# A change to a kernel

A Trainium2 kernel in Tile for eight cores. Each change is traced through the code before it is run; then its result is given, and at the end why.

## The inputs

From the reference program:

~~~python
D_MODEL = 1024
BATCH = 1
SEQ = 512
DEPTH = 1
ML_HEADS = 4
ML_HEAD_DIM = 128
ML_WIDTH = ML_HEADS * ML_HEAD_DIM
ML_CHUNK = 64
CONV_WIDTH = 4
AT_HEADS = 8
AT_HEAD_DIM = 64
AT_WIDTH = AT_HEADS * AT_HEAD_DIM
MIX_WIDTH = ML_WIDTH + AT_WIDTH
MOBA_BLOCK = 256
MOBA_TOPK = 3
MOBA_QCHUNK = 64
EPS = 1e-6
PROJ_SIZES = (2 * ML_WIDTH, ML_WIDTH, ML_WIDTH, ML_WIDTH, ML_HEADS, ML_HEADS, AT_WIDTH, AT_WIDTH, AT_WIDTH, AT_WIDTH)
PROJ_WIDTH = 4 * ML_WIDTH + ML_WIDTH + 2 * ML_HEADS + 4 * AT_WIDTH
kernel_name = 'hybrid_mlstm_moba_alibi'
_drawn_inputs = setup_float32
def setup_float32(seed: int = 0) -> dict:
    key = jax.random.key(0)
    ks = jax.random.split(key, 12)
    f32 = jnp.float32
    x = jax.random.normal(ks[0], (BATCH, SEQ, D_MODEL), f32)
    norm_w = 1.0 + 0.05 * jax.random.normal(ks[1], (DEPTH, D_MODEL), f32)
    w_in = jax.random.normal(ks[2], (DEPTH, D_MODEL, PROJ_WIDTH), f32) * D_MODEL ** -0.5
    b_igate = 0.1 * jax.random.normal(ks[3], (DEPTH, ML_HEADS), f32)
    b_fgate = jnp.linspace(3.0, 6.0, ML_HEADS, dtype=f32)[None, :] + 0.1 * jax.random.normal(ks[4], (DEPTH, ML_HEADS), f32)
    conv_w = jax.random.normal(ks[5], (DEPTH, CONV_WIDTH, 2 * ML_WIDTH), f32) * CONV_WIDTH ** -0.5
    conv_b = 0.02 * jax.random.normal(ks[6], (DEPTH, 2 * ML_WIDTH), f32)
    mlstm_norm_w = 1.0 + 0.05 * jax.random.normal(ks[7], (DEPTH, ML_WIDTH), f32)
    q_norm_w = 1.0 + 0.05 * jax.random.normal(ks[8], (DEPTH, AT_HEAD_DIM), f32)
    k_norm_w = 1.0 + 0.05 * jax.random.normal(ks[9], (DEPTH, AT_HEAD_DIM), f32)
    w_out = jax.random.normal(ks[10], (DEPTH, MIX_WIDTH, D_MODEL), f32) * MIX_WIDTH ** -0.5
    return {'x': x, 'norm_w': norm_w, 'w_in': w_in, 'b_igate': b_igate, 'b_fgate': b_fgate,
            'conv_w': conv_w, 'conv_b': conv_b, 'mlstm_norm_w': mlstm_norm_w,
            'q_norm_w': q_norm_w, 'k_norm_w': k_norm_w, 'w_out': w_out}
def setup_float32(seed=0):
    import zlib
    import numpy as np
    out = dict(_drawn_inputs(seed))
    spreads = {}
    factors = {'b_igate': 200.0, 'conv_b': 7.187, 'mlstm_norm_w': 3.007, 'q_norm_w': 8.0, 'k_norm_w': 8.0}
    for name, (base, spread) in spreads.items():
        noise = np.random.default_rng([zlib.crc32(name.encode()), seed]).standard_normal(out[name].shape)
        drawn = base * np.exp(spread * noise) if base else spread * noise
        out[name] = __import__('jax').numpy.asarray(drawn.astype(out[name].dtype))
    for name, factor in factors.items():
        out[name] = (out[name] * factor).astype(out[name].dtype)
    return out
def setup_inputs():
    return {k: jnp.asarray(v).astype(jnp.bfloat16) for k, v in setup_float32(0).items()}
~~~

## The kernel

This version passes the check below.

~~~python
import concourse.bass as bass
from concourse import mybir
BF = mybir.dt.bfloat16
F32 = mybir.dt.float32
OP = mybir.AluOpType
AF = mybir.ActivationFunctionType
ET = mybir.EngineType
NEG = -1e30
EPS = 1e-6
LNEXP = "natural_log_exp_and_others"
EXPTANH = "exp_and_others"
def input_shard_spec():
    return {"w_out": (None, None, ("core_a", "core_b", "hbm"))}
def _bc(col, n):
    return col.unsqueeze(2).broadcast_to([128, col.shape[1], n])
class _Arm:
    def __init__(self, tc, sb, ps, C, ins, pid, emit):
        self.tc, self.nc, self.sb, self.psp, self.C, self.ins, self.pid, self.emit = tc, tc.nc, sb, ps, C, ins, pid, emit
    def ps(self, shape, dt, name):
        return self.psp.tile(shape, dt, name=name, tag="b", bufs=6)
    def t(self, shape, dt, name):
        return self.sb.tile(shape, dt, name=name)
    def warm(self, n, w=512):
        for _ in range(n):
            self.nc.tensor.matmul(self.C["pw"][:, 0:w], self.C["ones"][:], self.C["wz"][:, 0:w], start=True, stop=True)
    def cols(self, rows, n, name):
        nc = self.nc
        pv = self.ps([128, n], BF, "p" + name)
        nc.tensor.transpose(pv[:], rows[0:n, :], self.C["ident"][0:n, 0:n])
        c = self.t([128, n], F32, name)
        nc.vector.tensor_copy(c[:], pv[:])
        return c
    def front(self):
        nc, C, xt = self.nc, self.C, self.C["xt"]
        xT = self.xT = self.t([128, 8, 512], BF, "xT")
        ss = self.ss = self.t([128, 4], F32, "ss")
        ja = self.t([128, 1024], BF, "ja")
        jd = self.t([128, 1024], BF, "jd")
        self.warm(5)
        nw = self.cols(C["rows"], 8, "nwc")
        def square(i, eng):
            if eng == 0:
                nc.scalar.activation(ja[:], xt[:, i, :], AF.Square, accum_out=ss[:, i:i + 1])
            else:
                nc.vector.tensor_tensor_reduce(jd[:], xt[:, i, :], xt[:, i, :], 1.0, 0.0, OP.mult, OP.add, ss[:, i:i + 1])
        square(0, 0)
        square(1, 1)
        for hf in range(2):
            pts = [self.ps([128, 4, 256], BF, f"pt{hf}{b}") for b in range(2)]
            for u in range(2):
                for k in range(8):
                    nc.tensor.transpose(pts[k % 2][:, k // 2, u * 128:(u + 1) * 128], xt[:, 2 * hf + u, k * 128:(k + 1) * 128], C["ident"][:])
            for k in range(8):
                dst, src = xT[:, k, hf * 256:(hf + 1) * 256], pts[k % 2][:, k // 2, :]
                if k % 2 == 0:
                    nc.scalar.mul(dst, src, nw[:, k:k + 1])
                else:
                    nc.vector.tensor_scalar_mul(dst, src, nw[:, k:k + 1])
        self.warm(6)
        square(2, 0)
        square(3, 1)
        L = self.t([128, 4], F32, "L")
        rs = self.rs = self.t([128, 4], F32, "rs")
        nc.scalar.activation(L[:], ss[:], AF.Ln, bias=C["eps"][:], scale=1.0 / 1024)
        nc.scalar.activation(rs[:], L[:], AF.Exp, scale=-0.5)
    def halve(self):
        hrs = self.t([128, 4], F32, "hrs")
        self.nc.gpsimd.tensor_scalar_mul(hrs[:], self.rs[:], 0.5)
        return hrs
    def arm(self, sb, pid):
        self.sb, self.pid = sb, pid
        return self
    def proj_cm(self, w, name, mid=None, at=1):
        p = self.ps([128, 512], F32, name)
        for k in range(8):
            self.nc.tensor.matmul(p[:], w[:, k, :], self.xT[:, k, :], start=(k == 0), stop=(k == 7))
            if mid and k == at:
                mid()
        return p
    def proj_tm(self, w, i, n, name):
        p = self.ps([128, n], F32, name)
        for k in range(8):
            self.nc.tensor.matmul(p[:], self.xT[:, k, i * 128:(i + 1) * 128], w[:, k, :], start=(k == 0), stop=(k == 7))
        return p
    def finish(self, y, i, scale, eng):
        nc = self.nc
        pt = self.ps([128, 128], BF, "pty")
        nc.tensor.transpose(pt[:], y, self.C["ident"][:])
        dst = self.C["send"][:, i, :]
        if eng == 0:
            nc.scalar.mul(dst, pt[:], scale)
        else:
            nc.vector.tensor_scalar_mul(dst, pt[:], scale)
        self.emit(i)
def _mlstm(A, load_wout):
    tc, nc, C, ins, pid = A.tc, A.nc, A.C, A.ins, A.pid
    w_in = ins["w_in"]
    def sect(off):
        return w_in[0, :, bass.ds(pid * 128 + off, 128)].rearrange("(k p) c -> p k c", p=128)
    wv = A.t([128, 8, 136], BF, "wv")
    wq = A.t([128, 8, 128], BF, "wq")
    wk = A.t([128, 8, 128], BF, "wk")
    woz = A.t([128, 8, 256], BF, "woz")
    cb = A.t([1, 2, 128], BF, "cb")
    gb = A.t([128, 8], BF, "gb")
    rows = A.t([16, 128], BF, "rowsm")
    nc.sync.dma_start(out=wv[:, :, 128:136], in_=w_in[0, :, 2560:2568].rearrange("(k p) c -> p k c", p=128))
    nc.sync.dma_start(out=wv[:, :, 0:128], in_=sect(1024))
    nc.sync.dma_start(out=gb[:, 0:4], in_=ins["b_igate"][0:1, :].broadcast_to([128, 4]))
    nc.sync.dma_start(out=gb[:, 4:8], in_=ins["b_fgate"][0:1, :].broadcast_to([128, 4]))
    nc.sync.dma_start(out=rows[0:4, :], in_=ins["conv_w"][0, :, bass.ds(pid * 128, 128)])
    nc.sync.dma_start(out=rows[4:8, :], in_=ins["conv_w"][0, :, bass.ds(pid * 128 + 512, 128)])
    nc.sync.dma_start(out=wq[:], in_=sect(0))
    nc.sync.dma_start(out=rows[8:9, :], in_=ins["mlstm_norm_w"][0:1, bass.ds(pid * 128, 128)])
    nc.sync.dma_start(out=cb[:], in_=ins["conv_b"][0:1, :].rearrange("o (h c) -> o h c", h=2)[:, :, bass.ds(pid * 128, 128)])
    nc.sync.dma_start(out=wk[:], in_=sect(512))
    nc.sync.dma_start(out=woz[:, :, 0:128], in_=sect(1536))
    nc.sync.dma_start(out=woz[:, :, 128:256], in_=sect(2048))
    load_wout()
    ident, ones, identF, onesF, trilF, zer = (C[n] for n in ("ident", "ones", "identF", "onesF", "trilF", "zer"))
    idb = identF[:].unsqueeze(1).broadcast_to([128, 4, 128])
    vb = A.t([128, 4, 129], BF, "vb")
    nc.gpsimd.memset(vb[:, :, 128:129], 1.0)
    xps = [A.t([128, 516], BF, f"xp{n}") for n in range(2)]
    for n in range(2):
        nc.gpsimd.memset(xps[n][:, 0:4], 0.0)
    rs = A.rs
    hrs = A.halve()
    wq4 = A.t([128, 1], F32, "wq4")
    dg = A.t([128, 8, 128], BF, "dg")
    g = A.t([128, 2, 4], F32, "g")
    gbd = gb[:].rearrange("p (a b) -> p a b", a=2)[:, :, bass.ds(pid, 1)].rearrange("p a b -> p (a b)")
    for i in range(4):
        pv = A.proj_tm(wv, i, 136, "pvt")
        if i == 0:
            dgR = A.t([128, 4, 128], F32, "dgR")
            nc.vector.tensor_mul(dgR[:], idb, _bc(rs[:], 128))
        gd = pv[:, 128:136].rearrange("p (a b) -> p a b", a=2)[:, :, bass.ds(pid, 1)].rearrange("p a b -> p (a b)")
        nc.vector.scalar_tensor_tensor(g[:, :, i], gd, rs[:, i:i + 1], gbd, OP.mult, OP.add)
        nc.scalar.mul(vb[:, i, 0:128], pv[:, 0:128], rs[:, i:i + 1])
        if i == 3:
            cols = A.cols(rows, 9, "mc")
            for n in range(8):
                nc.gpsimd.tensor_scalar_mul(dg[:, n, :], ident[:], cols[:, n:n + 1])
            nc.gpsimd.tensor_scalar_mul(wq4[:], cols[:, 8:9], 0.25)
    gi, gf = g[:, 0, :], g[:, 1, :]
    nf = A.t([128, 4], F32, "nf")
    nc.vector.scalar_tensor_tensor(nf[:], gf, -1.0, gf, OP.mult, OP.max)
    nc.scalar.activation(nf[:], nf[:], AF.Exp, scale=-1.0)
    nc.scalar.activation(nf[:], nf[:], AF.Ln, bias=1.0)
    lf = A.t([128, 4], F32, "lf")
    nc.vector.scalar_tensor_tensor(lf[:], gf, 0.0, nf[:], OP.min, OP.subtract)
    lc = A.t([128, 4], F32, "lc")
    nc.vector.tensor_tensor_scan(lc[:], lf[:], zer[:, 0:4], 0.0, OP.add, OP.add)
    pR = A.ps([128, 512], F32, "pR")
    nc.tensor.matmul(pR[:], onesF[:], dgR[:].rearrange("p a b -> p (a b)"), start=True, stop=True)
    rsb = A.t([128, 512], F32, "rsb")
    nc.scalar.copy(rsb[:], pR[:])
    nc.scalar.preload_act_table_set(EXPTANH)
    bc = A.t([128, 4], F32, "bc")
    ac = A.t([128, 4], F32, "ac")
    dgA = A.t([128, 4, 128], F32, "dgA")
    def cumsum():
        pb = A.ps([128, 4], F32, "pb")
        nc.tensor.matmul(pb[:], trilF[:], lf[:], start=True, stop=False)
        nc.tensor.matmul(pb[:], onesF[:], lc[:], start=False, stop=True)
        nc.vector.tensor_copy(bc[:], pb[:])
        nc.vector.tensor_sub(ac[:], gi, bc[:])
        nc.vector.tensor_mul(dgA[:], idb, _bc(ac[:], 128))
    pq = A.proj_cm(wq, "pq", mid=cumsum)
    nc.vector.tensor_mul(xps[0][:, 4:516], pq[:], rsb[:])
    pA = A.ps([128, 512], F32, "pA")
    nc.tensor.matmul(pA[:], onesF[:], dgA[:].rearrange("p a b -> p (a b)"), start=True, stop=True)
    M = A.t([128, 512], F32, "M")
    nc.vector.tensor_tensor_scan(M[:], pA[:], zer[:], 0.0, OP.max, OP.max)
    pk = A.proj_cm(wk, "pk")
    W = [A.t([128, 512 - 128 * j], F32, f"W{j}") for j in range(4)]
    def weights(j):
        nc.scalar.activation(W[j][:], M[:, 128 * j:512], AF.Exp, bias=ac[:, j:j + 1], scale=-1.0)
        nc.gpsimd.affine_select(W[j][:, 0:128], W[j][:, 0:128], pattern=[[1, 128]], compare_op=OP.is_ge, fill=0.0, base=0, channel_multiplier=-1)
    def conv(n):
        pc = A.ps([128, 512], F32, f"pc{n}")
        nc.tensor.matmul(pc[:], cb[:, n, :], C["orow"][:], start=True, stop=False)
        for t in range(4):
            nc.tensor.matmul(pc[:], dg[:, 4 * n + t, :], xps[n][:, 1 + t:513 + t], start=False, stop=(t == 3))
        e = A.t([128, 512], F32, f"e{n}")
        nc.scalar.activation(e[:], pc[:], AF.Tanh, scale=0.5)
        s = A.t([128, 512], BF, f"s{n}")
        nc.vector.scalar_tensor_tensor(s[:], e[:], 1.0, pc[:], OP.add, OP.mult)
        return s
    weights(0)
    nc.vector.tensor_mul(xps[1][:, 4:516], pk[:], rsb[:])
    E = A.t([128, 4], F32, "E")
    mj = A.t([128, 128], F32, "mj")
    for i in range(4):
        nc.vector.tensor_tensor_reduce(mj[:], M[:, i * 128:(i + 1) * 128], identF[:], 1.0, 0.0, OP.mult, OP.add, E[:, i:i + 1])
    nc.vector.tensor_add(E[:], E[:], bc[:])
    qT = conv(0)
    nc.scalar.activation(E[:], E[:], AF.Exp, scale=-1.0)
    nc.gpsimd.tensor_scalar_min(E[:], E[:], 1e18)
    weights(1)
    kT = conv(1)
    weights(2)
    weights(3)
    th = A.t([128, 4, 256], F32, "th")
    zs = A.t([128, 4, 128], F32, "zs")
    hs = A.t([128, 4, 128], F32, "hs")
    def gates(i):
        p = A.proj_tm(woz, i, 256, "poz")
        nc.scalar.activation(th[:, i, :], p[:], AF.Tanh, scale=hrs[:, i:i + 1])
        nc.vector.scalar_tensor_tensor(zs[:, i, :], th[:, i, 128:256], 1.0, p[:, 128:256], OP.add, OP.mult)
        nc.gpsimd.tensor_scalar_mul(zs[:, i, :], zs[:, i, :], rs[:, i:i + 1])
    gates(0)
    gates(1)
    gates(2)
    P = []
    def score(j):
        n = 512 - 128 * j
        pS = A.ps([128, 512], F32, f"pS{j}")
        nc.tensor.matmul(pS[:, 0:n], kT[:, 128 * j:128 * j + 128], qT[:, 128 * j:512], start=True, stop=True)
        pj = A.t([128, n], BF, f"P{j}")
        nc.vector.scalar_tensor_tensor(pj[:], pS[:, 0:n], 0.25 * 128 ** -0.5, W[j][:], OP.mult, OP.mult)
        P.append(pj)
    for j in range(4):
        score(j)
    gates(3)
    nc.scalar.preload_act_table_set(LNEXP)
    pns = [A.ps([128, 2, 129], F32, f"pn{h}") for h in range(2)]
    for i in range(4):
        for j in range(i + 1):
            nc.tensor.matmul(pns[i // 2][:, i % 2, :], P[j][:, 128 * (i - j):128 * (i - j) + 128], vb[:, j, :], start=(j == 0), stop=(j == i))
    A.warm(8)
    def head(h):
        d = A.t([128, 2, 2], F32, f"dn{h}")
        s = A.t([128, 2], F32, f"s2{h}")
        sl = slice(2 * h, 2 * h + 2)
        den = pns[h][:, :, 128:129].rearrange("p a b -> p (a b)")
        nc.vector.scalar_tensor_tensor(hs[:, sl, :], th[:, sl, 0:128], 1.0, pns[h][:, :, 0:128], OP.add, OP.mult)
        for u in range(2):
            sq = A.t([128, 128], F32, f"sq{h}{u}")
            nc.scalar.activation(sq[:], hs[:, 2 * h + u, :], AF.Square, scale=512 ** -0.5, accum_out=s[:, u:u + 1])
        nc.vector.scalar_tensor_tensor(d[:, 0, :], den, -1.0, E[:, sl], OP.mult, OP.max)
        nc.vector.tensor_max(d[:, 0, :], d[:, 0, :], den)
        nc.vector.scalar_tensor_tensor(d[:, 1, :], d[:, 0, :], EPS, d[:, 0, :], OP.mult, OP.mult)
        return d, s
    def scale(h, d, s):
        nc.vector.tensor_add(d[:, 1, :], d[:, 1, :], s[:])
        rr = A.t([128, 2], F32, f"r{h}")
        nc.scalar.activation(rr[:], d[:, 1, :], AF.Ln)
        nc.scalar.activation(rr[:], rr[:], AF.Exp, scale=-0.5)
        return rr
    def out(h, r):
        ys = []
        for u in range(2):
            i = 2 * h + u
            y = A.t([128, 128], BF, f"y{i}")
            nc.vector.scalar_tensor_tensor(y[:], hs[:, i, :], r[:, u:u + 1], zs[:, i, :], OP.mult, OP.mult)
            ys.append(y)
        return ys
    h0 = head(0)
    r0 = scale(0, *h0)
    h1 = head(1)
    r1 = scale(1, *h1)
    y01 = out(0, r0)
    y23 = out(1, r1)
    for i, y in enumerate(y01 + y23):
        A.finish(y[:], i, wq4[:], 1 - i % 2)
def _attn(A, load_wout):
    tc, nc, C, ins, pid = A.tc, A.nc, A.C, A.ins, A.pid
    w_in = ins["w_in"]
    def sect(off):
        return w_in[0, :, bass.ds(pid * 128 + (off - 512), 128)].rearrange("(k p) c -> p k c", p=128)
    wt = {n: A.t([128, 8, 128], BF, "aw" + n) for n in "qk"}
    wvz = A.t([128, 8, 256], BF, "awvz")
    rows = A.t([2, 128], BF, "rowsa")
    nc.sync.dma_start(out=wt["q"][:], in_=sect(2568))
    nc.sync.dma_start(out=wt["k"][:], in_=sect(3080))
    for u in range(2):
        nc.sync.dma_start(out=rows[0:1, u * 64:u * 64 + 64], in_=ins["q_norm_w"][0:1, :])
        nc.sync.dma_start(out=rows[1:2, u * 64:u * 64 + 64], in_=ins["k_norm_w"][0:1, :])
    nc.sync.dma_start(out=wvz[:, :, 0:128], in_=sect(3592))
    nc.sync.dma_start(out=wvz[:, :, 128:256], in_=sect(4104))
    load_wout()
    ident, ones = C["ident"], C["ones"]
    slope = A.t([128, 8], F32, "slope")
    for hd in range(8):
        nc.gpsimd.memset(slope[:, hd:hd + 1], 2.0 ** -(hd + 1))
    sl = slope[:, bass.ds(pid * 2 - 8, 2)]
    half = A.t([128, 2], F32, "half")
    nc.gpsimd.memset(half[:], 0.0)
    nc.gpsimd.memset(half[0:64, 0:1], 1.0)
    nc.gpsimd.memset(half[64:128, 1:2], 1.0)
    blk = A.t([128, 128], BF, "blk")
    nc.gpsimd.memset(blk[:], 0.0)
    nc.gpsimd.memset(blk[0:64, 0:64], 1.0 / 64)
    nc.gpsimd.memset(blk[64:128, 64:128], 1.0 / 64)
    va = A.t([128, 4, 2, 65], BF, "va")
    nc.gpsimd.memset(va[:, :, :, 64:65], 1.0)
    kr = A.t([128, 512], F32, "kr")
    nc.gpsimd.iota(kr[:], pattern=[[1, 512]], base=0, channel_multiplier=0, allow_small_or_imprecise_dtypes=True)
    kc = A.t([128, 4], F32, "kc")
    nc.gpsimd.iota(kc[:], pattern=[[128, 4]], base=0, channel_multiplier=1, allow_small_or_imprecise_dtypes=True)
    sls = A.t([128, 2], F32, "sls")
    nc.gpsimd.tensor_copy(sls[:], sl)
    al, bk = [], []
    for hd in range(2):
        a = A.t([128, 512], F32, f"al{hd}")
        nc.gpsimd.tensor_scalar_mul(a[:], kr[:], sls[:, hd:hd + 1])
        al.append(a)
        b = A.t([128, 4], F32, f"bk{hd}")
        nc.gpsimd.tensor_scalar_mul(b[:], kc[:], sls[:, hd:hd + 1])
        bk.append(b)
    rs = A.rs
    hrs = A.halve()
    em = A.t([128, 4], F32, "em")
    nc.vector.tensor_scalar(em[:], A.ss[:], EPS / 1024, EPS * EPS, OP.mult, OP.add)
    dE = A.t([128, 4, 128], BF, "dE")
    for i in range(4):
        nc.vector.tensor_scalar_mul(dE[:, i, :], ident[:], em[:, i:i + 1])
    qz = A.t([128, 2, 512], BF, "qz")
    kT = A.t([128, 512], BF, "kTa")
    zs = []
    def square(n, p):
        s = A.t([128, 512], BF, "sq" + n)
        nc.scalar.activation(s[:], p[:], AF.Square)
        return s
    def rnorm(n, s):
        pss = A.ps([128, 512], F32, "pss" + n)
        nc.tensor.matmul(pss[:], ones[:], dE[:].rearrange("p a b -> p (a b)"), start=True, stop=False)
        nc.tensor.matmul(pss[:], blk[:], s[:], start=False, stop=True)
        r = A.t([128, 512], F32, "r" + n)
        nc.scalar.activation(r[:], pss[:], AF.Ln)
        nc.scalar.activation(r[:], r[:], AF.Exp, scale=-0.5)
        return r
    def value(i):
        p = A.proj_tm(wvz, i, 256, "apv")
        nc.vector.tensor_scalar_mul(va[:, i, :, 0:64], p[:, 0:128].rearrange("p (a b) -> p a b", a=2), rs[:, i:i + 1])
        t = A.t([128, 128], F32, f"ath{i}")
        z = A.t([128, 128], F32, f"azs{i}")
        def gate():
            nc.scalar.activation(t[:], p[:, 128:256], AF.Tanh, scale=hrs[:, i:i + 1])
            nc.vector.scalar_tensor_tensor(z[:], t[:], 1.0, p[:, 128:256], OP.add, OP.mult)
            nc.gpsimd.tensor_scalar_mul(z[:], z[:], hrs[:, i:i + 1])
        zs.append(z)
        return gate
    pq = A.proj_cm(wt["q"], "apq")
    sq = square("q", pq)
    cols = A.cols(rows, 2, "ac2")
    wc = A.t([128, 1], F32, "wc")
    nc.gpsimd.tensor_scalar(wc[:], cols[:, 0:1], cols[:, 1:2], 0.125, OP.mult, OP.mult)
    nc.gpsimd.tensor_scalar_mul(half[:], half[:], wc[:])
    pk = A.proj_cm(wt["k"], "apk")
    sk = square("k", pk)
    mx = A.t([128, 2, 4], F32, "mx")
    dm = A.t([128, 2, 4, 128], BF, "dm")
    junk2 = A.t([128, 512], BF, "junk2")
    Ps = {}
    def rowmax(hd, i):
        n = 128 * (i + 1)
        pS = A.ps([128, 512], F32, "pSa")
        nc.tensor.matmul(pS[:, 0:n], qz[:, hd, 128 * i:n], kT[:, 0:n], start=True, stop=False)
        nc.tensor.matmul(pS[:, n - 128:n], ident[:], C["maskQ"][:], start=False, stop=True)
        nc.vector.tensor_tensor_reduce(junk2[:, 0:n], pS[:, 0:n], al[hd][:, 0:n], 1.0, -3e38, OP.add, OP.max, mx[:, hd, i:i + 1])
    def diag(hd):
        for i in range(4):
            nc.vector.tensor_scalar(dm[:, hd, i, :], ident[:], mx[:, hd, i:i + 1], -1.0, OP.mult, OP.mult)
    rq = rnorm("q", sq)
    g0 = value(0)
    for hd in range(2):
        nc.vector.scalar_tensor_tensor(qz[:, hd, :], pq[:], half[:, hd:hd + 1], rq[:], OP.mult, OP.mult)
    rk = rnorm("k", sk)
    nc.vector.tensor_mul(kT[:], pk[:], rk[:])
    nc.scalar.preload_act_table_set(EXPTANH)
    g1 = value(1)
    g0()
    rowmax(0, 0)
    rowmax(0, 1)
    g1()
    rowmax(0, 2)
    rowmax(0, 3)
    diag(0)
    value(2)()
    rowmax(1, 0)
    rowmax(1, 1)
    rowmax(1, 2)
    rowmax(1, 3)
    diag(1)
    def probs(hd, j):
        n = 512 - 128 * j
        pT = A.ps([128, 512], F32, "pTa")
        nc.tensor.matmul(pT[:, 0:n], kT[:, 128 * j:128 * j + 128], qz[:, hd, 128 * j:512], start=True, stop=False)
        nc.tensor.matmul(pT[:, 0:128], ident[:], C["maskT"][:], start=False, stop=False)
        nc.tensor.matmul(pT[:, 0:n], ones[:], dm[:, hd, j:4, :].rearrange("p a b -> p (a b)"), start=False, stop=True)
        pe = A.t([128, n], BF, f"pe{hd}{j}")
        nc.scalar.activation(pe[:], pT[:, 0:n], AF.Exp, bias=bk[hd][:, j:j + 1])
        Ps[hd, j] = pe
    def context(i):
        po = A.ps([128, 2, 65], F32, "apo")
        for hd in range(2):
            for j in range(i + 1):
                nc.tensor.matmul(po[:, hd, :], Ps[hd, j][:, 128 * (i - j):128 * (i - j) + 128], va[:, j, hd, :], start=(j == 0), stop=(j == i))
        rc = A.t([128, 2], F32, f"rc{i}")
        nc.vector.reciprocal(rc[:], po[:, :, 64:65].rearrange("p a b -> p (a b)"))
        y = A.t([128, 128], BF, f"ay{i}")
        for hd in range(2):
            nc.vector.scalar_tensor_tensor(y[:, hd * 64:hd * 64 + 64], po[:, hd, 0:64], rc[:, hd:hd + 1], zs[i][:, hd * 64:hd * 64 + 64], OP.mult, OP.mult)
        return y
    def leave(i, y):
        A.finish(y[:], i, 1.0, 1)
    probs(0, 0)
    probs(0, 1)
    value(3)()
    probs(0, 2)
    probs(0, 3)
    probs(1, 0)
    probs(1, 1)
    probs(1, 2)
    y0 = context(0)
    probs(1, 3)
    y1 = context(1)
    leave(0, y0)
    y2 = context(2)
    leave(1, y1)
    y3 = context(3)
    leave(2, y2)
    leave(3, y3)
    A.warm(6)
def kernel(tc, ins, outs):
    nc = tc.nc
    x, out = ins["x"], outs[0]
    grp = [list(range(8))]
    engines = {ET.PE, ET.Activation, ET.DVE, ET.Pool}
    with tc.sbuf_pool(name="main", bufs=1) as pool, tc.psum_pool(name="pf", bufs=1) as pfp, tc.psum_pool(name="pm", bufs=1) as pm:
        C = {}
        xt = C["xt"] = pool.tile([128, 4, 1024], BF, name="xt")
        for i in range(4):
            nc.sync.dma_start(out=xt[:, i, :], in_=x[0, i * 128:(i + 1) * 128, :])
        rows = C["rows"] = pool.tile([8, 128], BF, name="rows")
        nc.scalar.dma_start(out=rows[:], in_=ins["norm_w"][0, :].rearrange("(r c) -> r c", c=128))
        nc.scalar.preload_act_table_set(LNEXP)
        pid = nc.partition_id()
        send = C["send"] = pool.tile([128, 4, 128], BF, name="send")
        recv = pool.tile([128, 4, 8, 128], BF, name="recv")
        res = pool.tile([128, 4, 128], BF, name="res")
        full = pool.tile([128, 4, 8, 128], BF, name="full")
        wout = pool.tile([128, 8, 128], BF, name="wout")
        pf = [pfp.tile([128, 512], F32, name=f"pf{u}") for u in range(2)]
        C["pw"] = pf[0]
        def const(name, shape, dt):
            C[name] = pool.tile(shape, dt, name=name)
            return C[name]
        ones = const("ones", [128, 128], BF)
        nc.vector.memset(ones[:], 1.0)
        wz = const("wz", [128, 512], BF)
        nc.vector.memset(wz[:], 0.0)
        onesF = const("onesF", [128, 128], F32)
        nc.vector.memset(onesF[:], 1.0)
        identF = const("identF", [128, 128], F32)
        nc.gpsimd.affine_select(identF[:], onesF[:], pattern=[[1, 128]], compare_op=OP.is_equal, fill=0.0, base=0, channel_multiplier=-1)
        zer = const("zer", [128, 512], F32)
        nc.vector.memset(zer[:], 0.0)
        eps = const("eps", [128, 1], F32)
        nc.vector.memset(eps[:], EPS)
        ident = const("ident", [128, 128], BF)
        nc.vector.tensor_copy(ident[:], identF[:])
        orow = const("orow", [1, 512], BF)
        nc.vector.memset(orow[:], 1.0)
        trilF = const("trilF", [128, 128], F32)
        nc.gpsimd.affine_select(trilF[:], zer[:, 0:128], pattern=[[1, 128]], compare_op=OP.is_ge, fill=-1.0, base=0, channel_multiplier=-1)
        maskT = const("maskT", [128, 128], BF)
        nc.gpsimd.affine_select(maskT[:], zer[:, 0:128], pattern=[[1, 128]], compare_op=OP.is_ge, fill=NEG, base=0, channel_multiplier=-1)
        maskQ = const("maskQ", [128, 128], BF)
        nc.gpsimd.affine_select(maskQ[:], zer[:, 0:128], pattern=[[-1, 128]], compare_op=OP.is_ge, fill=NEG, base=0, channel_multiplier=1)
        def load_wout():
            nc.sync.dma_start(out=wout[:], in_=ins["w_out"][0, :, :].rearrange("(r p) c -> p r c", p=128))
        probe = pool.tile([128, 2, 8, 8], BF, name="probe")
        with tc.collective(replica_groups=grp, shared_outs=[recv[:], full[:], probe[:]], sems=10) as cc:
            def emit(i):
                cc.remote_dma_broadcast_einops(recv[:, i], send[:, i, :], remote_sem=cc.sems[i], repeat="R p c -> S p R c")
            def first(n):
                cc.remote_dma_broadcast_einops(probe[:, n], wz[:, 0:8], remote_sem=cc.sems[8 + n], repeat="R p c -> S p R c")
            with tc.manual_schedule(engines=engines):
                A = _Arm(tc, pool, pm, C, ins, pid, emit)
                A.front()
            with tc.If(pid < 4) as cmp:
                with tc.sbuf_pool(name="sm", bufs=1) as sb:
                    with tc.manual_schedule(engines=engines):
                        first(0)
                        _mlstm(A.arm(sb, nc.s_assert_within(pid, 0, 3)), load_wout)
            with cmp.Else():
                with tc.sbuf_pool(name="sa", bufs=1) as sb:
                    with tc.manual_schedule(engines=engines):
                        first(0)
                        _attn(A.arm(sb, nc.s_assert_within(pid, 4, 7)), load_wout)
            first(1)
            for i in range(4):
                cc.wait_inc(cc.sems[i], 16, acquire=[recv[:, i]])
            for i in range(4):
                p = pf[i % 2][:, (i // 2) * 128:(i // 2) * 128 + 128]
                for r in range(8):
                    nc.tensor.matmul(p, recv[:, i, r, :], wout[:, r, :], start=(r == 0), stop=(r == 7))
                nc.vector.tensor_add(res[:, i, :], p, xt[:, i, bass.ds(pid * 128, 128)])
                cc.remote_dma_broadcast_einops(full[:, i], res[:, i, :], remote_sem=cc.sems[4 + i], repeat="R p c -> S p R c")
            for i in range(4):
                cc.wait_inc(cc.sems[4 + i], 16, acquire=[full[:, i]])
                nc.sync.dma_start(out=out[0, i * 128:(i + 1) * 128, :], in_=full[:, i].rearrange("p r c -> p (r c)"))
            for n in range(2):
                cc.wait_inc(cc.sems[8 + n], 16, acquire=[probe[:, n]])
~~~

## The check

Each version is built for the chip and then run in the instruction-level simulator with its race detector on. The run must end, and the outputs must be finite and agree with the reference within bounds. A version can fail by a data race, a semaphore race, a deadlock, NaN or inf, wrong values, a read of memory that it has not written, or a refusal by the build. The simulator fills memory that was never written with NaN and refuses most reads of bytes that still belong to an earlier tile. Tile gives a tile its slot at its first write; tiles of one tag take their slots in the order in which the code first writes them, while other ready work may be reordered; a deadlock over slots is found when the kernel is built.

## Change 1, to the kernel above

~~~diff
--- before.py
+++ after.py
@@ -1,5 +1,6 @@
 import concourse.bass as bass
 from concourse import mybir
+from concourse.replica_groups import get_cc_xor_peer_info
 BF = mybir.dt.bfloat16
 F32 = mybir.dt.float32
 OP = mybir.AluOpType
@@ -10,12 +11,12 @@
 LNEXP = "natural_log_exp_and_others"
 EXPTANH = "exp_and_others"
 def input_shard_spec():
-    return {"w_out": (None, None, ("core_a", "core_b", "hbm"))}
+    return {}
 def _bc(col, n):
     return col.unsqueeze(2).broadcast_to([128, col.shape[1], n])
 class _Arm:
-    def __init__(self, tc, sb, ps, C, ins, pid, emit):
-        self.tc, self.nc, self.sb, self.psp, self.C, self.ins, self.pid, self.emit = tc, tc.nc, sb, ps, C, ins, pid, emit
+    def __init__(self, tc, sb, ps, C, ins, pid):
+        self.tc, self.nc, self.sb, self.psp, self.C, self.ins, self.pid = tc, tc.nc, sb, ps, C, ins, pid
     def ps(self, shape, dt, name):
         return self.psp.tile(shape, dt, name=name, tag="b", bufs=6)
     def t(self, shape, dt, name):
@@ -86,12 +87,12 @@
         nc = self.nc
         pt = self.ps([128, 128], BF, "pty")
         nc.tensor.transpose(pt[:], y, self.C["ident"][:])
-        dst = self.C["send"][:, i, :]
+        dst = self.C["send"][:, :, i, :]
+        src = pt[:].unsqueeze(1).broadcast_to([128, 2, 128])
         if eng == 0:
-            nc.scalar.mul(dst, pt[:], scale)
+            nc.scalar.mul(dst, src, scale)
         else:
-            nc.vector.tensor_scalar_mul(dst, pt[:], scale)
-        self.emit(i)
+            nc.vector.tensor_scalar_mul(dst, src, scale)
 def _mlstm(A, load_wout):
     tc, nc, C, ins, pid = A.tc, A.nc, A.C, A.ins, A.pid
     w_in = ins["w_in"]
@@ -116,7 +117,7 @@
     nc.sync.dma_start(out=wk[:], in_=sect(512))
     nc.sync.dma_start(out=woz[:, :, 0:128], in_=sect(1536))
     nc.sync.dma_start(out=woz[:, :, 128:256], in_=sect(2048))
-    load_wout()
+    load_wout(0, pid)
     ident, ones, identF, onesF, trilF, zer = (C[n] for n in ("ident", "ones", "identF", "onesF", "trilF", "zer"))
     idb = identF[:].unsqueeze(1).broadcast_to([128, 4, 128])
     vb = A.t([128, 4, 129], BF, "vb")
@@ -280,7 +281,7 @@
         nc.sync.dma_start(out=rows[1:2, u * 64:u * 64 + 64], in_=ins["k_norm_w"][0:1, :])
     nc.sync.dma_start(out=wvz[:, :, 0:128], in_=sect(3592))
     nc.sync.dma_start(out=wvz[:, :, 128:256], in_=sect(4104))
-    load_wout()
+    load_wout(1, pid - 4)
     ident, ones = C["ident"], C["ones"]
     slope = A.t([128, 8], F32, "slope")
     for hd in range(8):
@@ -439,11 +440,12 @@
         nc.scalar.dma_start(out=rows[:], in_=ins["norm_w"][0, :].rearrange("(r c) -> r c", c=128))
         nc.scalar.preload_act_table_set(LNEXP)
         pid = nc.partition_id()
-        send = C["send"] = pool.tile([128, 4, 128], BF, name="send")
-        recv = pool.tile([128, 4, 8, 128], BF, name="recv")
-        res = pool.tile([128, 4, 128], BF, name="res")
-        full = pool.tile([128, 4, 8, 128], BF, name="full")
-        wout = pool.tile([128, 8, 128], BF, name="wout")
+        send = C["send"] = pool.tile([128, 2, 4, 128], BF, name="send")
+        recv = pool.tile([128, 8, 128], BF, name="recv")
+        res = pool.tile([128, 2, 256], BF, name="res")
+        full = pool.tile([128, 2, 4, 2, 256], BF, name="full")
+        xres = pool.tile([128, 2, 256], BF, name="xres")
+        wout = pool.tile([128, 2, 8, 256], BF, name="wout")
         pf = [pfp.tile([128, 512], F32, name=f"pf{u}") for u in range(2)]
         C["pw"] = pf[0]
         def const(name, shape, dt):
@@ -471,38 +473,51 @@
         nc.gpsimd.affine_select(maskT[:], zer[:, 0:128], pattern=[[1, 128]], compare_op=OP.is_ge, fill=NEG, base=0, channel_multiplier=-1)
         maskQ = const("maskQ", [128, 128], BF)
         nc.gpsimd.affine_select(maskQ[:], zer[:, 0:128], pattern=[[-1, 128]], compare_op=OP.is_ge, fill=NEG, base=0, channel_multiplier=1)
-        def load_wout():
-            nc.sync.dma_start(out=wout[:], in_=ins["w_out"][0, :, :].rearrange("(r p) c -> p r c", p=128))
+        def load_wout(f, tile):
+            wv = ins["w_out"][0, :, :].rearrange("(r p) (h f c) -> f h p r c", p=128, h=2, f=2)
+            for h in range(2):
+                nc.sync.dma_start(out=wout[:, h], in_=wv[f, h])
+            xv = xt[:].rearrange("p t (h f c) -> f p t h c", h=2, f=2)
+            nc.gpsimd.tensor_copy(xres[:], xv[f][:, bass.ds(tile, 1), :, :].rearrange("p a h c -> p (a h) c"))
         probe = pool.tile([128, 2, 8, 8], BF, name="probe")
-        with tc.collective(replica_groups=grp, shared_outs=[recv[:], full[:], probe[:]], sems=10) as cc:
-            def emit(i):
-                cc.remote_dma_broadcast_einops(recv[:, i], send[:, i, :], remote_sem=cc.sems[i], repeat="R p c -> S p R c")
+        with tc.collective(replica_groups=grp, shared_outs=[recv[:], full[:], probe[:]], sems=5) as cc:
+            s_y, s_o, s_p = cc.sems[0], cc.sems[1:3], cc.sems[3:5]
             def first(n):
-                cc.remote_dma_broadcast_einops(probe[:, n], wz[:, 0:8], remote_sem=cc.sems[8 + n], repeat="R p c -> S p R c")
+                cc.remote_dma_broadcast_einops(probe[:, n], wz[:, 0:8], remote_sem=s_p[n], repeat="R p c -> S p R c")
             with tc.manual_schedule(engines=engines):
-                A = _Arm(tc, pool, pm, C, ins, pid, emit)
+                A = _Arm(tc, pool, pm, C, ins, pid)
                 A.front()
             with tc.If(pid < 4) as cmp:
                 with tc.sbuf_pool(name="sm", bufs=1) as sb:
                     with tc.manual_schedule(engines=engines):
-                        first(0)
                         _mlstm(A.arm(sb, nc.s_assert_within(pid, 0, 3)), load_wout)
             with cmp.Else():
                 with tc.sbuf_pool(name="sa", bufs=1) as sb:
                     with tc.manual_schedule(engines=engines):
-                        first(0)
                         _attn(A.arm(sb, nc.s_assert_within(pid, 4, 7)), load_wout)
-            first(1)
-            for i in range(4):
-                cc.wait_inc(cc.sems[i], 16, acquire=[recv[:, i]])
-            for i in range(4):
-                p = pf[i % 2][:, (i // 2) * 128:(i // 2) * 128 + 128]
-                for r in range(8):
-                    nc.tensor.matmul(p, recv[:, i, r, :], wout[:, r, :], start=(r == 0), stop=(r == 7))
-                nc.vector.tensor_add(res[:, i, :], p, xt[:, i, bass.ds(pid * 128, 128)])
-                cc.remote_dma_broadcast_einops(full[:, i], res[:, i, :], remote_sem=cc.sems[4 + i], repeat="R p c -> S p R c")
-            for i in range(4):
-                cc.wait_inc(cc.sems[4 + i], 16, acquire=[full[:, i]])
-                nc.sync.dma_start(out=out[0, i * 128:(i + 1) * 128, :], in_=full[:, i].rearrange("p r c -> p (r c)"))
-            for n in range(2):
-                cc.wait_inc(cc.sems[8 + n], 16, acquire=[probe[:, n]])
+            inc = cc.remote_dma_broadcast_einops(recv[:], send[:].rearrange("p b a c -> p (b a) c"), remote_sem=s_y, rearrange="R p S c -> S p R c")
+            cc.wait_inc(s_y, inc, acquire=[recv[:]])
+            with tc.manual_schedule(engines=engines):
+                for h in range(2):
+                    nc.tensor.matmul(pf[h][:, 0:256], ident[:], xres[:, h, :], start=True, stop=False)
+                for h in range(2):
+                    for r in range(8):
+                        nc.tensor.matmul(pf[h][:, 0:256], recv[:, r, :], wout[:, h, r, :], start=False, stop=(r == 7))
+                    if h == 0:
+                        nc.vector.tensor_copy(res[:, h, :], pf[h][:, 0:256])
+                    else:
+                        nc.scalar.copy(res[:, h, :], pf[h][:, 0:256])
+                    for arm in tc.SwitchCoreId([ET.Pool], n=128):
+                        rank = arm.logical % 8
+                        to = get_cc_xor_peer_info(arm.logical, rank)
+                        mask, n = 0, 0
+                        for b in range(16):
+                            if to.peer_dma_mask >> b & 1 and n < 8:
+                                mask, n = mask | 1 << b, n + 1
+                        assert n == 8
+                        cc.remote_dma(full[:, h, rank % 4, rank // 4, :], res[:, h, :], remote_sem=s_o[h], pid=to.peer_pid, routing_id=to.peer_routing_id, dma_engine_mask=mask)
+            ov = out[0, :, :].rearrange("(t p) (h c) -> h p t c", p=128, h=2)
+            with tc.If(pid == 0):
+                for h in range(2):
+                    cc.wait_inc(s_o[h], 64, acquire=[full[:, h]])
+                    nc.sync.dma_start(out=ov[h], in_=full[:, h].rearrange("p t f c -> p t (f c)"))
~~~

### Trace

1. The diff, hunk by hunk.
- A new import, `get_cc_xor_peer_info`.
- `input_shard_spec` returns `{}`, so `w_out` is [1, 1024, 1024] on every core.
- `_Arm` drops `emit`.
- `finish` writes `send[:, :, i, :]` from a broadcast of `pt`.
- `load_wout` takes `(f, tile)`.
- New shapes: send [128,2,4,128], recv [128,8,128], res [128,2,256], full [128,2,4,2,256], xres, wout [128,2,8,256].
- Semaphores fall from 10 to 5; `first` stays defined, but its three calls and both probe waits go.
- One exchange replaces four, the final matmul uses pf[0] and pf[1], results go through `cc.remote_dma` under `SwitchCoreId`, and only `pid == 0` waits and stores.

2. `w_out` loading. `"(r p) (h f c) -> f h p r c"` with h=2, f=2 gives c=256 and r=8. `wv[f, h]` is [128, 8, 256], the shape of `wout[:, h]`. With the old shard spec a core held only 128 columns, so 1024 columns need the empty spec, which is there. Column index is h·512 + f·256 + c.

3. `finish`. Is the new operand legal? `pt` is a BF [128,128] PSUM tile, and the source is [128,2,128] with a step of 0 in the middle. A ScalarE or VectorE read of bf16 in PSUM at its element size is allowed by the Trainium skill (PSUM page), and the output is in SBUF. Destination `send[:, :, i, :]` has two runs of 128, 512 elements apart. Shapes match. `emit` is no longer called anywhere, and the constructor call drops it too.

4. `xres`. `xt` is [p, t, (h f c)] with c=256. `xv[f]` is [p, t, h, c], partition first once f is indexed away. `bass.ds(tile, 1)` gives [128,1,2,256]; the merge (a h) has steps 1024 and 512, so it collapses to 2 with step 512. `tile` is `pid` in 0..3, or `pid - 4` from 4..7. GpSimd copies SBUF to SBUF with no PSUM. Every core runs one arm, each arm calls `load_wout`, and `xt` was loaded by the four DMAs before. So `xres` is written once before the residual matmul reads it.

5. The first exchange. Each arm calls `finish` for i=0..3: for i=0 it fills send[:,0,0] and send[:,1,0], for i=3 send[:,0,3] and send[:,1,3]. All 8 slices are written. The flattening (b a) makes S = 4b + a. Destination S=0 gets tile 0, S=3 tile 3, S=4 tile 0, S=7 tile 3. Core S<4 loaded f=0 and tile S; core S≥4 loaded f=1 and tile S−4. They agree. `recv[:, R, :]` is [channels, tokens] of source R, and the rows R·128.. of `w_out` are heads 0..3 of the mLSTM, then the attention pairs, as `wout[:, h, r, :]` has them.

6. Is the wait right? `inc` is the count returned by the call itself, and `wait_inc(s_y, inc, acquire=[recv[:]])` follows. `s_y` is `cc.sems[0]`, used by this exchange only. The slices [1:3] and [3:5] use five semaphores in all, matching `sems=5`.

7. The probe. Does anything still wait for it? Both `wait_inc(cc.sems[8 + n], ...)` lines left with the three sends, so no orphaned wait remains. `probe` still stands in `shared_outs` without a writer; no printed line reads it. How the builder treats a shared tile that is never written is not printed; `recv` and `full` likewise have no writer when the collective opens.

8. Final matmul. `pf[h]` is 512 fp32, one bank each. PE order: ident into pf[0] with start=True, ident into pf[1] with start=True, eight into pf[0], eight into pf[1]. Does the second start clear the first group's bits? By the Trainium skill (PSUM page), a first matmul clears the bank it writes and only that bank; pf[1] is another bank. The `warm` matmuls wrote pf[0] earlier on the same engine and are overwritten by the start. The sum is xres + Σ recvᵀ·wout in fp32, [128 tokens, 256], the old arithmetic with the residual moved inside. Both operands are bf16.

9. Evacuation. VectorE copies pf[0] while PE fills pf[1]; ScalarE copies pf[1] after its stop. Different banks, so no collision, and Tile orders each copy behind its own last matmul. `res[:, 0]` and `res[:, 1]` are separate slices.

10. The gather. For rank 0 the peer is logical ^ 0, itself; for rank 3, 3 ^ 3 = 0; for rank 7, 7 ^ 7 = 0. Every sender targets core 0 of its chip. Slots are rank%4, rank//4: rank 0 writes (0,0), rank 3 (3,0), rank 4 (0,1), rank 7 (3,1). Eight disjoint 256-element slots per h, filling `full[:, h]`.

11. Does 64 match? The mask keeps exactly 8 engines, `assert n == 8`. With one increment per participating engine, as the DMA page of the Trainium skill describes completion, eight senders give 8·8 = 64 for each `s_o[h]`. 64 is the total of all increments, so it cannot be met by a part. Separate semaphores serve h=0 and h=1. Whether `peer_dma_mask` has eight bits for every arm, the self-peer included, is in the helper, which is not printed.

12. Could a sender write `full` on core 0 too early? A sender issues only after `res`, which follows `recv`, which includes core 0's own piece. Core 0 has therefore entered the collective. `full` is never used locally before its acquire, and it has its own name in a bufs=1 pool. That ordering holds on every schedule.

13. Can core 0 stall? Pool's switch for h=0 depends on the VectorE copy, for h=1 on the ScalarE copy; neither depends on a wait for `s_o`. Core 0 sends its own parts before its final `If`. Other cores send unconditionally and skip the `If`, with no increments arriving on their `s_o`. No cycle.

14. The store. `ov[h]` is [p, t, 512], and `full[:, h]` becomes [p, t, (f c)], column h·512 + f·256 + c, matching step 2. Only core 0 writes `out`; before, all eight did. Whether the check reads other cores' copies is not printed; a result read from core 0 is complete.

15. Space. Bytes per partition: send +1024, recv −6144, wout +6144, xres +1024, the rest even: +2048. Growth is small; PSUM is unchanged at 2 + 6 banks.

16. Weighing. No certain fault follows from the printed lines. Remaining doubts are the storing by core 0 alone, the unused probe, and the eight-bit mask for the self-peer. The riskiest new access is the eight remote writes into `full` on core 0, closed by `cc.wait_inc(s_o[h], 64, acquire=[full[:, h]])`. The forecast is a pass.

Verdict before the run: it passes the check (chance of passing: 71 in 100).

### Result

The version passed the check.

## Why change 1 passed

A near version deadlocked:

~~~text
concourse.bass_interp.DeadlockException: Deadlock detected!
 Core 6 deadlocked waiting for Sem102 (collective_1_88), sem=0 is_ge 64 in instruction I-2643
 Core 6 deadlocked waiting for Sem97 (barrier_Pool_Activation_PE_DVE_SP_release), sem=0 is_ge 1 in instruction I-2062
~~~

From that version to this one:

~~~diff
--- before.py
+++ after.py
@@ -518,5 +518,6 @@
                         cc.remote_dma(full[:, h, rank % 4, rank // 4, :], res[:, h, :], remote_sem=s_o[h], pid=to.peer_pid, routing_id=to.peer_routing_id, dma_engine_mask=mask)
             ov = out[0, :, :].rearrange("(t p) (h c) -> h p t c", p=128, h=2)
-            for h in range(2):
-                cc.wait_inc(s_o[h], 64, acquire=[full[:, h]])
-                nc.sync.dma_start(out=ov[h], in_=full[:, h].rearrange("p t f c -> p t (f c)"))
+            with tc.If(pid == 0):
+                for h in range(2):
+                    cc.wait_inc(s_o[h], 64, acquire=[full[:, h]])
+                    nc.sync.dma_start(out=ov[h], in_=full[:, h].rearrange("p t f c -> p t (f c)"))
~~~

The easiest place to break is the wait on `s_o`. Every core sends its `res` pieces with `remote_sem=s_o[h]` to one peer. The index pattern and `with tc.If(pid == 0):` fit core 0 as the receiver, although the peer helper is not printed. Eight senders over eight engines give core 0 8·8 = 64 on each `s_o[h]`. The other seven cores get nothing.

In the near version, `cc.wait_inc(s_o[h], 64, acquire=[full[:, h]])` stood outside any `If`, so core 6 also announced 64 and read `full` for its store. Its message says the semaphore stayed at `sem=0` with `is_ge 64`. A count of 64 is asked only of `s_o`: the exchange on `s_y` ends at 16. So Sem102 is one of the two `s_o` slots. The message does not say whether I-2643 is the store held by its read of `full` or the wait at the kernel's end. The waiter on the barrier release is likely a consequence.

The deciding rule is settled from the tools: `wait_inc`, as it is called here, itself blocks nothing. Later accesses to the acquired buffer wait, and so does the kernel's end for every announced count. `with tc.If(pid == 0):` puts both announcement and store in an arm that seven cores skip. At the join the path that those seven cores take is padded up to the larger total, so the end wait is met there as well. Core 0 waits for increments that do arrive.

On a chip. No chip run of this version is shown, and a pass in the simulator leaves that open.

The trace in hindsight. The forecast was right. Step 13 decided it, with step 11: core 0 sends before its `If`, the others "skip the `If`, with no increments arriving on their `s_o`", and 8·8 = 64. Step 13 did not reach the wait at the kernel's end, which could have held the skipping cores too, or the join's padding, which satisfies that wait on them. Recounted: space is 1024 − 6144 + 6144 + 1024 = +2048 bytes. Step 10 rested on a guess about the unprinted peer helper and step 11 on its mask; the run settles both as far as the count of 64 and the values go. It also settles, for the simulator, that the unwritten `probe` and the store by core 0 alone are accepted.

To carry over. When an all-to-all exchange becomes a gather to one core, check that the announced count and every access to the acquired buffer sit only where increments arrive, because announced counts are also waited for at the kernel's end.
